# Modulated transformer layer with two gated feed-forward blocks around attention

A Trainium2 kernel in Tile, and a series of changes to it. Each change is traced through the code, then its result is given.

The kernel runs a gated feed-forward block, an attention mixer and a second gated feed-forward block, each modulated by a conditioning vector. Most matrix products split both operands into a high and a low part and use three matmuls, and the up products of the latent rows are arranged as seven block products over sums such as `S1` to `S4`. The 128 context rows go through a separate generator, `ctx_ffn`, whose steps are emitted by `tick` between the main products. All products share the eight `[P, 512]` tiles of pool `ps`, each one full bank by the PSUM page of the Trainium skill, while weights pass through five `raw` slots and the `op` slots. Dependencies follow the order of the code, and a tile waits for a slot of its tag until the last reader of an earlier tile is done.

## The inputs

The reference program's inputs, by name, type and shape:

~~~text
x_prompt: float32 [1, 128, 1024]
x_sample: float32 [1, 1024, 1024]
cache_k: float32 [1, 1, 128, 2, 128]
cache_v: float32 [1, 1, 128, 2, 128]
c: float32 [1, 1024]
c_ctx: float32 [1024]
w_mod: float32 [1, 1024, 9216]
b_mod: float32 [1, 9216]
ln_g: float32 [1, 3, 1024]
ln_b: float32 [1, 3, 1024]
ffn1_w1: float32 [1, 1024, 5632]
ffn1_w2: float32 [1, 2816, 1024]
w_in: float32 [1, 1024, 4096]
q_norm_g: float32 [1, 128]
k_norm_g: float32 [1, 128]
pool_w: float32 [1, 4, 128, 128]
pool_scale: float32 [1, 512]
w_up_attn: float32 [1, 1024, 1024]
w_up_pool: float32 [1, 512, 1024]
w_out: float32 [1, 1024, 1024]
ffn2_w1: float32 [1, 1024, 5632]
ffn2_w2: float32 [1, 2816, 1024]
~~~

## The kernel

This version passes the check below. Parts that the changes do not touch are left out, as marked.

~~~python
from collections import deque
from contextlib import ExitStack
from functools import partial
import concourse.bass as bass
import concourse.tile as tile
from concourse import mybir
from concourse._compat import with_exitstack
from concourse.masks import make_identity
F32 = mybir.dt.float32
F32R = mybir.dt.float32r
BF16 = mybir.dt.bfloat16
AF = mybir.ActivationFunctionType
ALU = mybir.AluOpType
AX = mybir.AxisListType
P = 128
D = 1024
KC = 8
NF = 22
G = 3
GT = 384
NT = 1152
HD = 128
ALPHA = 2.0 ** 0.25
EPS = 1e-6
SCALE = float(HD) ** -0.5
WINDOWS = (2, 4, 8, 16)
CTX0 = 8
LAT0 = 8 + 128 + 16
PW = LAT0 + 1024 + 8
LAT, CTX = 0, 1
LAG = 3
DVE_KC = (1, 4, 6)
LATE = 3
ORDER = "SSSTVTVTV"
class Layer:
    def __init__(self, tc, a, ctx):
# ... lines 37 to 40 left out
        self.const = ep(tc.tile_pool(name="const", bufs=1))
        self.ph = self.xs = self.hs = None
        self.feed = ep(tc.tile_pool(name="feed", bufs=1))
        self.mods = iter(())
        self.ps = ep(tc.tile_pool(name="ps", bufs=8, space=bass.MemoryType.PSUM))
        self.dram = ep(tc.tile_pool(name="dram", bufs=1, space=bass.MemoryType.DRAM))
    def name(self, s):
        self.n += 1
        return f"{s}_{self.n}"
    def add_side(self, gen):
        self.side.append(gen)
    def tick(self, n=1):
        for _ in range(n):
            while self.side:
                try:
                    next(self.side[0])
                    break
                except StopIteration:
                    self.side.popleft()
    def flush(self):
        while self.side:
            self.tick()
    def bank(self):
        return self.ps.tile([P, 512], F32, tag="w", name=self.name("w"))
    def xslot(self, shape=(P, 2, GT)):
        return self.xs.tile(list(shape), F32R, tag="x", name=self.name("x"), bufs=12)
    def qslot(self):
        return self.hs.tile([P, 2, GT], F32, tag="q", name=self.name("q"), bufs=12)
    def kvslot(self, dt=F32R, shape=(P, 2, GT)):
        return self.hs.tile(list(shape), dt, tag="kv", name=self.name("kv"), bufs=12)
    def t(self, shape, tag, dt=F32, bufs=2, pool=None):
        return (pool or self.ph).tile(list(shape), dt, tag=tag, name=self.name(tag), bufs=bufs)
    def split(self, hi, lo, src):
        self.nc.scalar.activation(hi, src, AF.Copy)
        self.nc.vector.tensor_tensor(lo, src, hi.bitcast(F32), ALU.subtract)
    def load(self, out, src):
        self.last_load = self.nc.sync.dma_start(out, src).ins
    def raw_tile(self):
        return self.feed.tile([P, D], F32, tag="raw", name=self.name("raw"), bufs=5)
    def raw(self, src, n=D):
        r = self.raw_tile()[:, :n]
        self.load(r if len(src.shape) == 2 else r.rearrange("p (a b) -> p a b", a=src.shape[1]), src)
        return r
    def weight(self, src, n=D):
        r = self.raw(src, n)
        hi, lo = self.opnd()[:, :n], self.opnd()[:, :n]
        self.split(hi, lo, r)
        return hi, lo
    def mm3(self, out, lhs, rhs, start, stop):
        (lh, ll), (rh, rl) = lhs, rhs
        mm = partial(self.nc.tensor.matmul, skip_group_check=True)
        mm(out, lhsT=lh, rhs=rh, start=start, stop=False)
        mm(out, lhsT=lh, rhs=rl, start=False, stop=False)
        mm(out, lhsT=ll, rhs=rh, start=False, stop=stop)
    def transpose(self, out, src):
        self.nc.tensor.transpose(out, src, self.ident)
    def rows(self, t):
        return slice(t * P, (t + 1) * P)
    def setup(self):
        nc, a, c = self.nc, self.a, self.const
        self.sil_t = c.tile([P, 2, KC], F32, tag="silt", name="silt")
        nc.sync.dma_start(self.sil_t, a["c_t"])
        self.ones = c.tile([1, P], F32, tag="gr", name="ones", bufs=1)
        nc.vector.memset(self.ones, 1.0)
        self.sil = [c.tile([P, D], F32, tag=f"sil{cond}", name=f"sil{cond}") for cond in range(2)]
        nc.scalar.activation(self.sil_t, self.sil_t, AF.Silu)
        self.bmod = c.tile([P, 72], F32, tag="bmod", name="bmod")
        nc.gpsimd.dma_start(self.bmod, a["b_mod"])
        self.ident = c.tile([P, P], F32, tag="ident", name="ident")
        make_identity(nc, self.ident)
        self.mhalf = c.tile([P, 16], F32, tag="mhalf", name="mhalf")
        nc.gpsimd.memset(self.mhalf, -0.5)
        self.mod = c.tile([P, 2, 72], F32, tag="mod", name="mod")
        self.modulators = [c.tile([P, 2, 2, KC], F32, tag=f"md{i}", name=f"md{i}") for i in range(3)]
        dd = lambda s, n: self.dram.tile(list(s), F32, tag=n, name=n)
# ... lines 116 to 121 left out
    def spread(self, cond, rows):
        for h, row in enumerate(rows):
            b = self.bank()
            self.nc.tensor.matmul(b, lhsT=self.ones, rhs=row[:1], start=True, stop=True)
            self.nc.scalar.activation(self.sil[cond][:, h * 512 : (h + 1) * 512], b, AF.Silu)
    def head_chunk(self, src):
        tag = "b2" if self.chunks < 8 else "b1"
        self.chunks += 1
        w = self.pools[tag].tile([P, D], F32, tag=tag, name=self.name("wm"), bufs=12 if tag == "b2" else 8)
        self.load(w if len(src.shape) == 2 else w.rearrange("p (a b) -> p a b", a=src.shape[1]), src)
        return w
    def junk(self):
        if "tmp" in self.pools:
            return self.pools["tmp"].tile([P, D], BF16, tag="tmp", name=self.name("junk"), bufs=6)
        return self.t([P, D], "junk", dt=BF16, bufs=1)
    def mod_block(self, b, src):
        nc = self.nc
        w = self.raw(src)
        for cond in range(2):
# ... lines 141 to 145 left out
            yield
    def shift_scale(self, i, kind, cond, ks, m):
        b = self.bmod[:, (3 * i + kind) * KC + ks.start : (3 * i + kind) * KC + ks.stop]
        o = self.modulators[i][:, kind, cond, ks]
        if kind == 0:
            self.nc.vector.tensor_tensor(o, m, b, ALU.add)
        else:
            self.nc.vector.scalar_tensor_tensor(o, m, 1.0, b, ALU.add, ALU.add)
# ... lines 154 to 184 left out
    def mod_part(self, part):
        for b in range(part * KC, (part + 1) * KC):
            yield from self.mod_block(b, self.a["w_mod"][b - 2 * KC])
        nc, c = self.nc, self.const
        i, kind = divmod(part, 3)
        cols = slice(part * KC, (part + 1) * KC)
        for cond in range(2):
            m, b = self.mod[:, cond, cols], self.bmod[:, cols]
            if kind < 2:
                self.shift_scale(i, kind, cond, slice(0, KC), m)
            else:
                gt = c.tile([P, KC], F32, tag="gt", name=self.name("gt"), bufs=2)
                nc.vector.tensor_tensor(gt, m, b, ALU.add)
                if i != 1:
                    nc.vector.tensor_scalar(gt, gt, 0.5, None, ALU.mult)
                b = self.bank()
                nc.tensor.transpose(b[:KC, :P], gt, self.ident)
                gr = c.tile([KC, P], F32, tag="gr", name=self.name("gr"), bufs=1)
                nc.scalar.activation(gr, b[:KC, :P], AF.Copy)
                nc.gpsimd.dma_start(self.gate_d[i][cond], gr)
        yield
    def modulate(self, slot, src, i, kc, g, m=None):
        m = self.raw_tile()[:, :GT] if m is None else m
        if g == 0:
            self.modulated(m[:, :P], src[:, :P], i, CTX, kc)
            self.modulated(m[:, P:], src[:, P:], i, LAT, kc)
        else:
            self.modulated(m, src, i, LAT, kc)
        self.split(slot[:, 0, :], slot[:, 1, :], m)
    def x_early(self, src, i, out, wait):
        t = lambda tag, n: self.pools["xr"].tile([P, n], F32, tag=tag, name=self.name(tag), bufs=2)
        def load(q):
            r = t("xr", 768)
            self.nc.gpsimd.dma_start(r.rearrange("p (a b) -> p a b", a=3), src[0][:, :, q * 256 : (q + 1) * 256])
            return r
# ... lines 220 to 244 left out
    def norm_consts(self, i, pool):
        nc, a = self.nc, self.a
        lg = self.t([P, D], "lg", bufs=1, pool=pool)
        lb = self.t([P, D], "lb", bufs=1, pool=pool)
        with self.tc.issue_after(self.last_load):
            nc.sync.dma_start(lg, a["ln_g"][i].partition_broadcast(P))
            nc.sync.dma_start(lb, a["ln_b"][i].partition_broadcast(P))
        return lg, lb
    def norm_gates(self, i, pool):
        out = []
        for cond in range(2):
            t = self.t([P, D], f"gate{cond}", bufs=1, pool=pool)
            flat = self.gate_d[i][cond].rearrange("k p -> (k p)")
            self.nc.sync.dma_start(t, flat.partition_broadcast(P))
            out.append(t)
        return out
    def residual_norm(self, g, acc, *args):
        for j in range(3):
            yield from self.norm_tile(3 * g + j, (acc[0][j], acc[1][j]), *args)
# ... lines 264 to 288 left out
    def open_pools(self, stack, name, tags):
        tile_pool = lambda t: self.tc.tile_pool(name=f"{name}_{t}", bufs=1, reuse_waits="tile")
        self.pools = {t: stack.enter_context(tile_pool(t)) for t in tags}
        self.ph = None
    def opnd(self):
        self.n_op += 1
        if "op2" in self.pools and self.n_op % 4 == 0:
            return self.pools["op2"].tile([P, 1024], F32R, tag="op2", name=self.name("op"), bufs=2)
        return self.pools["op"].tile([P, 1024], F32R, tag="op", name=self.name("op"), bufs=self.op_bufs)
    def tsum(self):
        return self.pools["ts"].tile([P, 2, 512], F32, tag="ts", name=self.name("ts"), bufs=2)
    def tmp(self):
        return self.pools["tmp"].tile([P, 512], F32, tag="tmp", name=self.name("tmp"), bufs=6)
    def pc(self, dt=F32):
        bufs = 8 if "xm" in self.pools else 12
        return self.pools["pc"].tile([P, 512], dt, tag="pc", name=self.name("pc"), bufs=bufs)
    def xm(self, dt=F32):
        return self.pools["xm"].tile([P, 512], dt, tag="xm", name=self.name("xm"), bufs=4)
    def part_place(self, tag, bufs):
        return self.pools[tag].tile([P, 2, 512], F32R, tag=tag, name=self.name(tag), bufs=bufs)
    def parted(self, src, tag, bufs, t=None):
        t = self.part_place(tag, bufs) if t is None else t
        self.split(t[:, 0, :], t[:, 1, :], src)
        return t[:, 0, :], t[:, 1, :]
    def wide(self, src, n=1024):
        if n == 512:
            o = self.opnd()
            hi, lo = o[:, :512], o[:, 512:]
        else:
            hi, lo = self.opnd(), self.opnd()
        self.split(hi, lo, src)
        return hi, lo
    def flat(self, t):
        return t.rearrange("p a b -> p (a b)")
    def modulated(self, out, src, i, cond, kc):
        md = self.modulators[i]
        self.nc.scalar.activation(
            out, src, AF.Identity, bias=md[:, 0, cond, kc : kc + 1], scale=md[:, 1, cond, kc : kc + 1]
        )
    def piece_place(self, n, kc):
        if n == 0 and "b2" not in self.pools:
            return self.xm()
        if n == 0 and (kc >= 4 or "xm" in self.pools):
            return self.pools["b2"].tile([P, 512], F32, tag="b2", name=self.name("xp"), bufs=12)
        return self.pc()
    def piece_input(self, n, kc):
        m = self.piece_place(n, kc)
        self.nc.sync.dma_start(m, self.a["x_l"][n, kc])
        self.modulated(m, m, 0, LAT, kc)
        return m
    def piece_dram(self, n, kc):
        src = self.x2_d[1 + n][:, :, kc * P : (kc + 1) * P]
        if n == 0:
            r = self.raw(src, 512)
        else:
            r = self.pools["b2"].tile([P, 512], F32, tag="b2", name=self.name("xr"), bufs=12)
            self.nc.gpsimd.dma_start(r.rearrange("p (a b) -> p a b", a=4), src)
        b = self.bank()
        for t in range(4):
            self.transpose(b[:, t * P : (t + 1) * P], r[:, t * P : (t + 1) * P])
        m = self.piece_place(n, kc)
        self.modulated(m, b, 2, LAT, kc)
        return m
    def first_operand(self, piece, kc):
        m = piece(0, kc)
        self.first.append(m)
        self.A["A11" if kc < 4 else "A12"].append(self.parted(m, "ax", 8))
    def open_early(self, right):
        right.close()
        tile_pool = lambda t: self.tc.tile_pool(name=f"up2_{t}", bufs=1, side="right", reuse_waits="tile")
        for t in ("ax", "xm"):
            self.pools[t] = right.enter_context(tile_pool(t))
        self.begin_operands()
        def gen():
            for kc in range(KC):
                self.first_operand(self.piece_dram, kc)
                yield
            yield from self.ctx_whole_dram()
        self.add_side(gen())
    def begin_operands(self):
        self.first = []
        self.A = {n: [] for n in ("A11", "A12", "A22", "S1", "S2", "S3", "S4")}
    def sum_operands(self, piece, k):
        tt = self.nc.vector.tensor_tensor
        s, r = piece(1, k), piece(1, k + 4)
        tt(s, s, r, ALU.add)
        self.A["S1"].append(self.parted(s, "b1", 8))
        return s, r
    def next_operand(self, k, s, r):
        self.nc.vector.tensor_tensor(s, s, self.first[k], ALU.subtract)
        self.A["S2"].append(self.parted(s, "b1", 8))
    def last_operands(self, k, s, r):
        tt = self.nc.vector.tensor_tensor
        x = self.first[k + 4]
        tt(x, x, s, ALU.subtract)
        early = self.part_place("b2", 12) if "xm" in self.pools else None
        self.A["S4"].append(self.parted(x, "b2", 12))
        tt(s, r, s, ALU.subtract)
        self.A["S3"].append(self.parted(s, "b2", 12, early))
        self.A["A22"].append(self.parted(r, "b2", 12))
    def ctx_whole_input(self):
        self.xf = [self.tmp() for _ in range(2)]
        for h, x in enumerate(self.xf):
            self.nc.sync.dma_start(x, self.a["x_c"][h])
            for k in range(4):
                js, kc = slice(k * P, (k + 1) * P), 4 * h + k
                self.modulated(x[:, js], x[:, js], 0, CTX, kc)
    def ctx_parts_input(self):
        self.xc = [(self.pc(F32R), self.pc(F32R)) for _ in range(2)]
        for h in range(2):
            m = self.pc()
            self.nc.sync.dma_start(m, self.a["x_c"][h])
            for k in range(4):
                js = slice(k * P, (k + 1) * P)
                self.modulated(m[:, js], m[:, js], 0, CTX, 4 * h + k)
            self.split(self.xc[h][0], self.xc[h][1], m)
    def ctx_whole_dram(self):
        self.xf = []
        for h in range(2):
            r = self.raw(self.x2_d[0][:, h * 512 : (h + 1) * 512], 512)
            b = self.bank()
            x = self.xm()
            self.xf.append(x)
            js = [slice(j * P, (j + 1) * P) for j in range(4)]
            for j in js:
                self.transpose(b[:, j], r[:, j])
            for k, j in enumerate(js):
                self.modulated(x[:, j], b[:, j], 2, CTX, 4 * h + k)
            yield
    def ctx_parts_dram(self):
        self.xc = []
        for x in self.xf:
            hi, lo = self.xm(F32R), self.pc(F32R)
            self.split(hi, lo, x)
            self.xc.append((hi, lo))
    def ctx_up(self, b, w, kc, n, whole):
        ks = slice(kc % 4 * P, (kc % 4 + 1) * P)
        if whole:
            r = self.raw(w, 2 * n)
            for s in range(2):
                self.nc.tensor.matmul(
                    b[s][:, :n], lhsT=self.xf[kc // 4][:, ks], rhs=r[:, s * n : (s + 1) * n],
                    start=kc == 0, stop=kc == KC - 1,
                )
                yield
            return
        hi, lo = self.wide(self.raw(w, 2 * n), 2 * n)
        xh, xl = self.xc[kc // 4]
        for s in range(2):
            ns = slice(s * n, (s + 1) * n)
            self.mm3(b[s][:, :n], (xh[:, ks], xl[:, ks]), (hi[:, ns], lo[:, ns]), kc == 0, kc == KC - 1)
            yield
    def ctx_ffn(self, i, x, w1c, w1t, w2):
        nc = self.nc
        whole, parts = x
        if whole:
            whole()
        yield
        acc = None
        for c in range(6):
            n = 256 if c == 5 else 512
            banks = [self.bank(), self.bank()]
            if c == 1:
                parts()
            for kc in range(KC):
                yield from self.ctx_up(banks, w1t[kc] if c == 5 else w1c[c, kc], kc, n, c == 0)
            h = self.tmp() if c == 0 else self.pc()
            nc.scalar.activation(h[:, :n], banks[0][:, :n], AF.Silu)
            nc.vector.tensor_tensor(h[:, :n], h[:, :n], banks[1][:, :n], ALU.mult)
            yield
            if acc is None:
                acc = [self.bank(), self.bank()]
            b = self.bank()
            for j in range(n // P):
                self.transpose(b[:, j * P : (j + 1) * P], h[:, j * P : (j + 1) * P])
            hh, hl = self.pc(F32R), self.pc(F32R)
            self.split(hh[:, :n], hl[:, :n], b[:, :n])
            yield
            for j in range(n // P):
                f = 4 * c + j
                js = slice(j * P, (j + 1) * P)
                hi, lo = self.wide(self.raw(w2[f]))
                for d in range(2):
                    ds = slice(d * 512, (d + 1) * 512)
                    self.mm3(acc[d], (hh[:, js], hl[:, js]), (hi[:, ds], lo[:, ds]), f == 0, f == NF - 1)
                    yield
        for d in range(2):
            o = self.pc()
            nc.scalar.activation(o, acc[d], AF.Copy)
            nc.gpsimd.dma_start(self.fc_d[i][:, d * 512 : (d + 1) * 512], o)
            yield
    def up_unit(self, b, name, w, k, start, stop):
        ks = slice(k * P, (k + 1) * P)
        self.mm3(b, (w[0][:, ks], w[1][:, ks]), self.A[name][k], start, stop)
    def up_prod(self, b, name, w, start, ticks=1):
        for k in range(4):
            self.up_unit(b, name, w, k, start and k == 0, k == 3)
        self.tick(ticks)
        if name in ("A12", "S2", "A22"):
            next(self.mods, None)
    def keep_h(self, m, n, h, h_d):
        f, kh = m % 11, m // 11
        self.nc.gpsimd.dma_start(h_d[f // 2][:, 2 * kh + n, f % 2, :], h)
    def h_sums(self, m, h1, h2, h_d):
# ... lines 493 to 496 left out
        g, j = divmod(m - 11, 2)
        r = self.raw(h_d[g][:, 0:2, j, :])
        s2, s1 = r[:, :512], r[:, 512:]
        tt(s1, s1, h2, ALU.add)
        tt(s2, s1, s2, ALU.subtract)
        nc.gpsimd.dma_start(h_d[g][:, 4:6, j, :], r.rearrange("p (a b) -> p a b", a=2))
        for w, h in ((6, h1), (7, h2)):
            s = self.pc()
            tt(s, h, s2, ALU.subtract)
            nc.gpsimd.dma_start(h_d[g][:, w, j, :], s)
    def up_pair(self, m, w1, h_d):
        nc = self.nc
        add, sub = (partial(nc.vector.tensor_tensor, op=o) for o in (ALU.add, ALU.subtract))
        halves = lambda t: (t[:, :512], t[:, 512:])
        ra, rb = self.raw(w1[2 * m]), self.raw(w1[2 * m + 1])
        (b11, b21), (b12, b22) = halves(ra), halves(rb)
        hi, lo = self.wide(ra)
        Y = self.bank()
        self.up_prod(Y, "A11", (hi[:, :512], lo[:, :512]), True)
        s1 = self.tmp()
        nc.scalar.activation(s1, Y, AF.Copy)
        yield
        t = self.tsum()
        sub(t[:, 0, :], b12, b11)
        sub(t[:, 1, :], b22, t[:, 0, :])
        t12 = self.wide(self.flat(t))
        Z = self.bank()
        self.up_prod(Z, "A12", (hi[:, 512:], lo[:, 512:]), True, 1 + self.spare * (m < 10))
        add(s1, Z, s1)
        nc.scalar.activation(s1, s1, AF.Silu)
        yield
        w22 = self.wide(b22, 512)
        X = self.bank()
        self.up_prod(X, "S1", [halves(w)[0] for w in t12], True)
        s5 = self.tmp()
        nc.scalar.activation(s5, X, AF.Copy)
        yield
        sub(b11, t[:, 1, :], b11)
        sub(b21, b21, t[:, 1, :])
        t34 = self.wide(ra)
        self.up_prod(Y, "S2", [halves(w)[1] for w in t12], False)
        u2 = self.tmp()
        nc.scalar.activation(u2, Y, AF.Copy)
        yield
        self.up_prod(X, "S4", w22, False)
        add(u2, X, u2)
        nc.vector.tensor_tensor(u2, u2, s1, ALU.mult)
        self.keep_h(m, 0, u2, h_d)
        yield
        self.up_prod(Y, "S3", [halves(w)[0] for w in t34], False)
        add(s5, Y, s5)
        yield
        self.up_prod(Y, "A22", [halves(w)[1] for w in t34], False)
        sa = self.tmp()
        nc.scalar.activation(sa, Y, AF.Silu)
# ... lines 552 to 555 left out
    def lead_half(self, w1, ab, p, row):
        return w1[2 * p + ab][:, row * 512 : (row + 1) * 512]
    def lead_prod(self, b, name, w, start):
        for k in range(4):
            self.up_unit(b, name, w, k, start and k == 0, k == 3)
    def lead_first(self, w1, norm):
        W = [self.wide(self.raw(self.lead_half(w1, 0, p, 0), 512), 512) for p in range(4)]
        Y = []
        for p in range(4):
            if p == 2:
                for _ in norm:
                    pass
            Y.append(self.bank())
            self.lead_prod(Y[p], "A11", W[p], True)
        return Y
    def lead(self, w1, h_d, piece, make, Y=None):
        nc = self.nc
        add, sub = (partial(nc.vector.tensor_tensor, op=o) for o in (ALU.add, ALU.subtract))
        copy = lambda out, b: nc.scalar.activation(out, b, AF.Copy)
        R = range(4)
        half = partial(self.lead_half, w1)
        part = lambda ab, p, row: self.raw(half(ab, p, row), 512)
        prod = self.lead_prod
        def ready(kc):
            make(kc)
            self.first_operand(piece, kc)
        def second(p, b, whole):
            if whole:
                prod(b, "A12", W2[p], True)
            add(s1[p], b, s1[p])
            nc.scalar.activation(s1[p], s1[p], AF.Silu)
        S = []
        begun = Y is not None
        if not begun:
            ready(0)
            W = [self.wide(part(0, p, 0), 512) for p in R]
            Y = [self.bank() for p in R]
            for kc in range(4):
                ready(kc + 1)
                if kc == 2:
                    W2 = [self.wide(part(0, p, 1), 512) for p in R]
                for p in R:
                    self.up_unit(Y[p], "A11", W[p], kc, kc == 0, kc == 3)
            s1 = [self.tmp() for p in R]
            for p in R:
                copy(s1[p], Y[p])
            Z = [self.bank() for p in range(2)]
            for k in range(4):
                if k < 3:
                    ready(5 + k)
                if k >= 2:
                    S += [self.sum_operands(piece, j) for j in (2 * k - 4, 2 * k - 3)]
                for p in range(2):
                    self.up_unit(Z[p], "A12", W2[p], k, k == 0, k == 3)
            for p in R:
                second(p, Z[p] if p < 2 else self.bank(), p >= 2)
        else:
            W2 = [self.wide(part(0, p, 1), 512) for p in R]
            s1 = [self.tmp() for p in R]
            for p in R:
                copy(s1[p], Y[p])
            for p in R:
                second(p, self.bank(), True)
        ts = [self.tsum() for _ in range(2)]
        T = [ts[p // 2][:, p % 2, :] for p in R]
        X, s5 = [], []
        def first_sum(p):
            r = self.raw_tile()
            for ab in range(2):
                self.load(r[:, ab * 512 : (ab + 1) * 512], half(ab, p, 0))
            sub(T[p], r[:, 512:], r[:, :512])
        if begun:
            for p in R:
                first_sum(p)
            W = [self.wide(T[p], 512) for p in R]
            self.tick(18)
            self.first = [piece(0, k) for k in R]
            X = [self.bank() for _ in range(2)]
            for k in R:
                S.append(self.sum_operands(piece, k))
                for p in range(2):
                    self.up_unit(X[p], "S1", W[p], k, k == 0, k == 3)
            for p in (2, 3):
                X.append(self.bank())
                prod(X[p], "S1", W[p], True)
                if p == 2:
                    self.first += [piece(0, 4 + k) for k in R]
            for k in R:
                self.next_operand(k, *S[k])
        else:
            for p in R:
                first_sum(p)
            W = [self.wide(T[p], 512) for p in R]
            self.tick(18)
            for p in R:
                X.append(self.bank())
                prod(X[p], "S1", W[p], True)
                self.next_operand(p, *S[p])
        for p in R:
            r = part(1, p, 1)
            sub(T[p], r, T[p])
            prod(Y[p], "S2", self.wide(T[p], 512), False)
            self.last_operands(p, *S[p])
        for p in R:
            s5.append(self.pc())
            copy(s5[p], X[p])
            u2 = self.tmp()
            copy(u2, Y[p])
            prod(X[p], "S4", self.wide(part(1, p, 1), 512), False)
            add(u2, X[p], u2)
            nc.vector.tensor_tensor(u2, u2, s1[p], ALU.mult)
            self.keep_h(p, 0, u2, h_d)
        for p in R:
            r = part(0, p, 0)
            sub(r, T[p], r)
            prod(Y[p], "S3", self.wide(r, 512), False)
            add(s5[p], Y[p], s5[p])
            r = part(0, p, 1)
            sub(r, r, T[p])
            prod(Y[p], "A22", self.wide(r, 512), False)
            sa = self.tmp()
            nc.scalar.activation(sa, Y[p], AF.Silu)
            nc.vector.tensor_tensor(s5[p], s5[p], sa, ALU.mult)
            self.keep_h(p, 1, s5[p], h_d)
            if p == 0:
                self.tick(5)
    def up(self, w1, h_d):
        cur = self.up_pair(4, w1, h_d)
        next(cur), next(cur)
        for m in range(4, NF):
            nxt = self.up_pair(m + 1, w1, h_d) if m + 1 < NF else iter(())
            for _ in range(3):
                next(cur)
            next(nxt, None)
            next(cur)
            next(nxt, None)
            next(cur)
            cur = nxt
    def down(self, i, w2, h_d, norms, order, half, last):
# ... lines 695 to 697 left out
        ops = lambda: self.pools["so"].tile([P, 1024], F32R, tag="so", name=self.name("so"), bufs=12 if last else 6)
        where = {"M1": 0, "M2": 2, "M4": 3, "M6": 4, "M5": 5, "M3": 6, "M7": 7}
        chain = [None] * len(groups)
        def left(name, g):
            c = groups[g][1]
            r = self.pools["sr"].tile([P, 1024], F32, tag="sr", name=self.name("sr"), bufs=4 if last else 3)[:, : c * 512]
            self.load(r.rearrange("p (a b) -> p a b", a=c), h_d[g][:, where[name], :c, :])
            hi, lo = ops()[:, : c * 512], ops()[:, : c * 512]
            self.split(hi, lo, r)
            return hi, lo
        def weights(f, c, kh, cols):
            r = self.raw_tile()
            for j in range(c):
                self.load(r[:, j * 512 : (j + 1) * 512], w2[11 * kh + f + j][:, cols * 512 : (cols + 1) * 512])
            return r[:, : c * 512]
        def right(name, g):
# ... lines 714 to 730 left out
            return hi, lo
        def unit(b, S, T, c, j, first, end, cols=slice(0, 512)):
            js = lambda k: slice(k * 512 + j * P, k * 512 + (j + 1) * P)
            for k in range(c):
                ks = slice(k * 512 + cols.start, k * 512 + cols.stop)
                self.mm3(b, (S[0][:, js(k)], S[1][:, js(k)]), (T[0][:, ks], T[1][:, ks]), first and k == 0, end and k == c - 1)
        whole, split = (1, 1, 1, 1), (1, 1, 1, 2)
        def product(name, acc, start, done, tail=2, ticks=1, parts=whole):
            kept = []
            n = len(groups)
            for pos, g in enumerate([n - 1] + list(range(n - 1))):
                c = groups[g][1]
                S, T = left(name, g), right(name, g)
# ... lines 744 to 759 left out
        Y = [self.bank() for _ in range(4)]
        X = [self.bank() for _ in range(4)]
# ... lines 762 to 768 left out
        def done2(j):
            copy(y2[j][:, 0, :], Y[j])
            self.add_side(norm(half[1] + j, y2[j]))
        product("M4", Y, False, done2)
        product("M3", X, False, lambda j: add(y1[j][:, 1, :], X[j], y1[j][:, 1, :]), ticks=3)
        Z = [self.bank() for _ in range(4)]
        def done1(j):
            add(y1[j][:, 0, :], Z[j], y1[j][:, 0, :])
            self.add_side(norm(half[0] + j, y1[j]))
        finish = []
        def begin():
            for j in range(4):
                finish.append(norm.last(half[0] + j, y1[j], split[j]))
                yield
        def done_last(j, b, k):
            while len(finish) <= j:
                self.tick()
            finish[j](b, k)
# ... lines 787 to 794 left out
    def ctx_sum(self, i):
        y = self.t([P, 2, 512], "yc", bufs=1, pool=self.pools["in"])
        with self.tc.issue_after(self.last_load):
            self.nc.sync.dma_start(self.flat(y), self.fc_d[i])
        return y
    def norms(self, i, res_of, dst):
# ... lines 801 to 807 left out
        def residual(t):
            if not last_stage(i):
                res = self.t([P, D], "res", bufs=2, pool=self.pools["in"])
                nc.gpsimd.dma_start(res, res_of(t))
                return res
            res = self.t([P, D], "tc", bufs=6, pool=self.pools["tc"])
            with self.tc.issue_after(self.last_load):
                nc.sync.dma_start(res, res_of(t))
            return res
        def small(n, bufs=2):
            return self.t([P, 1], n, bufs=bufs, pool=self.pools.get("sm"))
        def last(t, y, parts):
            tt, stt, ts = nc.vector.tensor_tensor, nc.vector.scalar_tensor_tensor, nc.vector.tensor_scalar
            res = residual(t)
# ... lines 822 to 854 left out
        def norm(t, y):
# ... lines 856 to 862 left out
            nc.vector.scalar_tensor_tensor(y, res, ALPHA, y, ALU.mult, ALU.add, accum_out=mu)
            nc.vector.tensor_scalar(mu, mu, -1.0 / D, None, ALU.mult)
            nc.scalar.activation(res, y, AF.Square, bias=mu, accum_out=rs)
            nc.gpsimd.tensor_scalar(rs, rs, 1.0 / D, EPS, ALU.mult, ALU.add)
# ... lines 867 to 874 left out
    def ffn(self, i, head, res_of, dst, order, half, beside=None, begun=None):
# ... lines 876 to 878 left out
        with ExitStack() as st:
            self.spare = 0 if begun else 1
            if begun:
                keep, Y, below = begun
                st.callback(below)
                self.open_pools(st, "up" + s, ("op2", "ts", "b1", "tmp", "pc", "b2"))
                self.pools.update(keep)
            else:
                Y = None
                self.op_bufs = 8
                self.open_pools(st, "up" + s, ("tmp", "pc", "op", "ts", "b1", "ax", "b2"))
                self.begin_operands()
            piece, make, ctx_x, mods = head()
            context = self.ctx_ffn(i // 2, ctx_x, a["w1c_" + s], a["w1t_" + s], a["w2_" + s])
            self.add_side(context)
            self.lead(a["w1_" + s], h_d, piece, make, Y)
            self.mods = mods
            self.up(a["w1_" + s], h_d)
# ... lines 897 to 901 left out
        with ExitStack() as st:
            self.open_pools(st, "down" + s, ("tc", "xr", "y", "in", "so", "op", "sr", "rest") if i == 0 else ("op", "tc", "rest", "y", "so", "sr", "in", "sm"))
            self.op_bufs = 6 if i == 0 else 12
            self.ph = self.pools["rest"]
            self.down(i // 2, a["w2_" + s], h_d, lambda: self.norms(i, res_of, dst), order, half, last_stage(i))
    def head_input(self):
        nc, a = self.nc, self.a
        def mods():
            for part in range(2, 5):
                yield from self.mod_part(part)
        self.chunks = 0
        rows = [self.pc() for _ in range(4)]
        for h, row in enumerate(rows):
            nc.sync.dma_start(row[:1], a["c_rows"][h // 2][:, h % 2 * 512 : (h % 2 + 1) * 512])
        def make(kc):
            if kc == 0:
                self.spread(0, rows[:2])
            self.mod_head(kc)
            if kc == 0:
                self.spread(1, rows[2:])
        return self.piece_input, make, (self.ctx_whole_input, self.ctx_parts_input), mods()
    def head_dram(self):
        return self.piece_dram, lambda kc: None, (None, self.ctx_parts_dram), self.mod_part(8)
    def x2_of(self, t):
        return self.x2_d[0] if t == 0 else self.x2_d[1 + (t - 1) // 4][:, (t - 1) % 4]
    def down_unit(self, acc, w, lhs, j, first, last):
        js = slice(j * P, (j + 1) * P)
        for part, wi, f, l in ((0, 0, first, False), (0, 1, False, False), (1, 0, False, last)):
            for h in range(2):
                self.nc.tensor.matmul(
                    acc[h][j], lhsT=lhs[:, part, js], rhs=w[wi][:, h * 512 : (h + 1) * 512], start=f, stop=l
                )
    def group_down(self, units, lhs, twice=0):
        acc = [[self.bank() for _ in range(3)] for _ in range(2)]
        n = units.shape[0]
        for kc in range(n):
            w = self.weight(units[kc])
            self.tick(2 if kc < twice else 1)
            for j in range(3):
                self.down_unit(acc, w, lhs[kc], j, kc == 0, kc == n - 1)
        return acc
    def mixer_in(self, first, pool):
# ... lines 944 to 946 left out
        self.kc_T = pool.tile([P, 2, P], F32, tag="kcT", name="kcT")
        self.vc = [pool.tile([P, 256], F32R, tag=f"vc{i}", name=f"vc{i}") for i in range(2)]
        with tc.tile_pool(name="pq", bufs=2, reuse_waits="tile") as pq:
            self.ph = pq
            qg = pq.tile([P, 2, HD], F32, tag="qg", name="qg", bufs=1)
# ... lines 952 to 957 left out
            ck = pq.tile([P, 2, P], F32, tag="kvs", name="ck")
            nc.sync.dma_start(ck, a["cache_k"])
            self.split(self.kT[0][0][:, :, :P], self.kT[0][1][:, :, :P], ck)
            cv = pq.tile([P, 256], F32, tag="kvs", name="cv")
            nc.sync.dma_start(cv, a["cache_v"])
            self.split(self.v[0][0][:, 0, :], self.v[0][1][:, 0, :], cv)
            xT = first
            for g in range(G):
# ... lines 966 to 971 left out
    def rope_table(self, t, w, qg, pq):
        nc = self.nc
        cs = self.t([P, 2, 64], "cs", pool=pq)
        nc.scalar.dma_start(cs, self.a["rope"][:, t])
        tb = self.t([P, 4, 64], "tb", pool=pq)
        for k, (trig, half) in enumerate(((0, 0), (1, 1), (1, 0), (0, 1))):
            nc.gpsimd.tensor_tensor(tb[:, k, :], cs[:, trig, :], qg[:, w, half * 64 : half * 64 + 64], ALU.mult)
        return tb
    def rms_scale(self, ss, n, scale):
        nc = self.nc
        r = self.t([P, 8], "rr")
        nc.gpsimd.tensor_scalar(r[:, :n], ss, 1.0 / HD, EPS, ALU.mult, ALU.add)
        nc.gpsimd.tensor_tensor(r[:, :n], r[:, :n], self.mhalf[:, :n], ALU.pow)
        if scale != 1.0:
            nc.gpsimd.tensor_scalar(r[:, :n], r[:, :n], scale, None, ALU.mult)
        return r[:, :n]
    def rope(self, x, o, tb, nh, pq):
        nc = self.nc
        bc = lambda k: tb[:, k, :].unsqueeze(1).broadcast_to([P, nh, 64])
        x1, x2 = x[:, :, :64], x[:, :, 64:]
        for dst, y1, y2, k, op in ((o[:, :, :64], x1, x2, 0, ALU.subtract), (o[:, :, 64:], x1, x2, 2, ALU.add)):
            tt = self.t([P, 8, 64], "rt", pool=pq, bufs=1)[:, :nh, :]
            nc.vector.tensor_tensor(dst, y1, bc(k), ALU.mult)
            nc.vector.tensor_tensor(tt, y2, bc(k + 1), ALU.mult)
            nc.vector.tensor_tensor(dst, dst, tt, op)
# ... lines 997 to 1039 left out
    def queries(self, g, acc, qg, pq):
# ... lines 1041 to 1067 left out
        yield from self.staggered(chain, turn)
    def feature_block(self, w, xT, paced=True):
        wh, wl = self.weight(w)
        acc = self.bank()
# ... lines 1072 to 1105 left out
        def gate(d):
            sg = self.t([P, 2, GT], "sg")
            for s in range(2):
                acc = self.feature_block(a["w_gate"][2 * d + s], xT, d > (3 if g + 1 == G else 0))
                nc.scalar.activation(sg[:, s, :], acc[:, :GT], AF.Sigmoid)
            nc.gpsimd.dma_start(self.sg_d[g][d], sg.rearrange("p a b -> p (a b)"))
# ... lines 1112 to 1129 left out
            def late():
                for i in range(4 - LATE, 4):
                    pin(i)
                    yield
            self.late = late()
    def pooling(self, pool):
        nc, a = self.nc, self.a
        pwh, pwl = self.weight(a["pool_w"], 4 * P)
        psc = pool.tile([P, 4], F32, tag="psc", name="psc")
        nc.sync.dma_start(psc, a["pool_scale"])
        edge = pool.tile([P, 4, 16], F32, tag="edge", name="edge")
# ... lines 1141 to 1221 left out
    def scores(self, t, hp, s, qh, ql):
# ... lines 1223 to 1225 left out
        S = []
# ... lines 1227 to 1245 left out
    def probs(self, s, pr, pT):
        for c in range(G):
            b = self.bank()
            for j in range(3):
                self.transpose(b[:, j * P : (j + 1) * P], pr[:, c, j * P : (j + 1) * P])
            ph, pl = pT[c]
            self.split(ph[:, :, s, :], pl[:, :, s, :], b[:, :GT].rearrange("p (j t) -> p j t", j=3))
            yield
# ... lines 1254 to 1271 left out
    def attention(self, pool):
# ... lines 1273 to 1289 left out
        V = nothing
        for n in range(n2 + LAG + 2):
# ... lines 1292 to 1294 left out
            S = T = nothing
            if n < n2:
                S = self.scores(*pairs[k], s, st[k][0], st[k][1])
            m = n - LAG
            if 0 <= m < n2:
# ... lines 1300 to 1302 left out
                T = self.probs(sm, pr.pop(m), st[km][2])
            m = n - LAG - 2
            if m >= 0 and m % 2 == 0:
                V = self.values(*pairs[m // 2], st.pop(m // 2)[2])
# ... lines 1307 to 1346 left out
    def run(self):
# ... lines 1348 to 1351 left out
        def beside():
            self.xs = right.enter_context(tc.tile_pool(name="xs", bufs=1, side="right", reuse_waits="tile"))
# ... lines 1354 to 1360 left out
        Y = self.mixer(x, right)
        def below(*_):
            right.close()
            mix.close()
        self.ffn(2, self.head_dram, self.x2_of, lambda t: a["y"][self.rows(t)], None, (1, 5), begun=(self.pools, Y, below))
    def mixer(self, x, right):
        tc, a = self.tc, self.a
        with tc.tile_pool(name="pin", bufs=1, reuse_waits="tile") as pool, tc.tile_pool(
            name="hs", bufs=1, reuse_waits="tile"
        ) as self.hs:
            self.pin = [pool.tile([P, PW], F32, tag=f"pin{i}", name=f"pin{i}") for i in range(4)]
            self.q = [[self.qslot() for _ in range(4)] for _ in range(G)]
            with tc.tile_pool(name="mix", bufs=1, reuse_waits="tile") as mix:
                self.mix = mix
                def mods():
                    for part in (5, 6):
                        yield from self.mod_part(part)
                self.mods = mods()
                self.mixer_in(x, mix)
                with tc.tile_pool(name="at", bufs=1, reuse_waits="tile") as ap:
                    self.ph = ap
                    self.attention(ap)
            with tc.tile_pool(name="uo", bufs=1, reuse_waits="tile") as ap:
# ... lines 1384 to 1399 left out
def last_stage(i):
    return i == 2
@with_exitstack
def layer_kernel(ctx: ExitStack, tc: tile.TileContext, a):
    Layer(tc, a, ctx).run()
_OUTS = {"y": (NT, D), "new_k": (P, 256), "new_v": (P, 256)}
# ... lines 1406 to 1409 left out
    def cols(w, nb):
        k = w.shape[0] // P
        return con(w.reshape(k, P, nb, P).transpose(2, 1, 0, 3)).reshape(nb, P, k * P)
    def paired(w):
        b = cols(w, w.shape[1] // P)
        n = b.shape[0] // 2
        return con(b.reshape(2, n, P, -1).transpose(1, 0, 2, 3)).reshape(2 * n, P, -1)
    def chunks(w, at, n, width):
        b = w.reshape(KC, P, 2, -1)[..., at : at + n * width].reshape(KC, P, 2, n, width)
        return con(b.transpose(3, 0, 1, 2, 4)).reshape(n, KC, P, 2 * width)
# ... lines 1420 to 1476 left out
def kernel(**inputs):
# ... lines 1478 to 1481 left out
    a = {k: nc.dram_tensor(k, v.shape, F32, kind="ExternalInput").ap() for k, v in arrays.items()}
    for k, shape in _OUTS.items():
        a[k] = nc.dram_tensor(k, shape, F32, kind="ExternalOutput").ap()
# ... lines 1485 to 1495 left out
~~~

## The check

Each version is built for the chip and then run in the instruction-level simulator with its race detector on. The run must end, and the outputs must be finite and agree with the reference within bounds. A version can fail by a data race (a PSUM bank conflict among them), a semaphore race, a deadlock, NaN or inf, wrong values, a read of memory that it has not written, or a refusal by the build. The simulator fills memory that was never written with NaN and refuses most reads of bytes that still belong to an earlier tile. Tile gives a tile its slot at its first write; tiles of one tag take their slots in the order in which the code first writes them, while other ready work may be reordered; a deadlock over slots is found when the kernel is built.

## Change 1, to the kernel above

~~~diff
--- before.py
+++ after.py
@@ -627,8 +627,8 @@
         if begun:
             for p in R:
                 first_sum(p)
+            self.tick(9)
             W = [self.wide(T[p], 512) for p in R]
-            self.tick(18)
             self.first = [piece(0, k) for k in R]
             X = [self.bank() for _ in range(2)]
             for k in R:
@@ -645,11 +645,8 @@
         else:
             for p in R:
                 first_sum(p)
-            W = [self.wide(T[p], 512) for p in R]
-            self.tick(18)
-            for p in R:
                 X.append(self.bank())
-                prod(X[p], "S1", W[p], True)
+                prod(X[p], "S1", self.wide(T[p], 512), True)
                 self.next_operand(p, *S[p])
         for p in R:
             r = part(1, p, 1)
~~~

The change builds each `wide(T[p], 512)` inside the `first_sum` loop and drops `tick(18)` in the not-begun branch of `lead`, and puts `tick(9)` before `W` in the begun branch. Two things are to be checked: whether the eight `ps` banks cover `Y`, `X`, the `piece_dram` banks and the context's `banks`, and whether the six `tmp` slots suffice with the later-started `xf` tiles.

In the begun branch `Y` holds four of the eight `ps` slots from `lead_first` until its `A22` products. `tick(9)` runs the context's first `yield` and eight `ctx_up` steps, two per `kc`, so `banks` stays open after four of eight blocks; the `Silu` that reads it is step 18. After `sum_operands(piece, 0)`, the first `up_unit` calls give `X[0]` and `X[1]` slots: 4 + 2 + 2 = 8.

`sum_operands(piece, 1)` then needs a bank for the `transpose` in `piece_dram`. `X` and `Y` wait for `S1` and `S2` operands made from that transpose. `banks` waits for blocks 4 to 7, which start at `tick(5)` in the last loop. Their `raw` loads stand behind four for `piece(0, 4 + k)`, which wait for later banks, and behind an `S4` weight in the fifth slot. That weight cannot be split, since `W` and the `S2` operands fill six `op` and two `op2` slots.

The `tmp` slots suffice: the other branch starts `xf` after every `s1` and `u2` of `lead` has its last reader. The bank circle never opens.

Verdict: it deadlocks.

Result: the version deadlocked.

~~~text
DeadlockException: Deadlock detected!
Tile w_3308_17235 (needed by I-17236, InstMatmult from kernel.py::96) is waiting for a slot of tag 'w' of pool 'ps' (bufs=8); all of that tag's slots are held by w_3238_16913, w_3239_16926, w_3252_16984, w_3253_16997, w_3276_17137, w_3277_17138, w_3298_17203, w_3299_17204.
Tile raw_3372_17539 (needed by I-17540, InstDMACopy from kernel.py::77) is waiting for a slot of tag 'raw' of pool 'feed' (bufs=5); all of that tag's slots are held by raw_3329_17330, raw_3332_17339, raw_3335_17348, raw_3338_17357, raw_3368_17515.
Tile op_3369_17517 (needed by I-17518, InstActivation from kernel.py::74) is waiting for a slot of tag 'op' of pool 'mix_op' (bufs=6); all of that tag's slots are held by op_3282_17155, op_3283_17158, op_3284_17161, op_3347_17398, op_3352_17427, op_3357_17456.
[cut]
~~~

## Change 2, to the kernel above

~~~diff
--- before.py
+++ after.py
@@ -337,12 +337,7 @@
         self.modulated(m, m, 0, LAT, kc)
         return m
     def piece_dram(self, n, kc):
-        src = self.x2_d[1 + n][:, :, kc * P : (kc + 1) * P]
-        if n == 0:
-            r = self.raw(src, 512)
-        else:
-            r = self.pools["b2"].tile([P, 512], F32, tag="b2", name=self.name("xr"), bufs=12)
-            self.nc.gpsimd.dma_start(r.rearrange("p (a b) -> p a b", a=4), src)
+        r = self.raw(self.x2_d[1 + n][:, :, kc * P : (kc + 1) * P], 512)
         b = self.bank()
         for t in range(4):
             self.transpose(b[:, t * P : (t + 1) * P], r[:, t * P : (t + 1) * P])
@@ -363,7 +358,7 @@
             for kc in range(KC):
                 self.first_operand(self.piece_dram, kc)
                 yield
-            yield from self.ctx_whole_dram()
+            yield from self.ctx_x_dram()
         self.add_side(gen())
     def begin_operands(self):
         self.first = []
@@ -402,25 +397,18 @@
                 js = slice(k * P, (k + 1) * P)
                 self.modulated(m[:, js], m[:, js], 0, CTX, 4 * h + k)
             self.split(self.xc[h][0], self.xc[h][1], m)
-    def ctx_whole_dram(self):
-        self.xf = []
+    def ctx_x_dram(self):
+        self.xc = [(self.xm(F32R), self.xm(F32R)) for _ in range(2)]
         for h in range(2):
-            r = self.raw(self.x2_d[0][:, h * 512 : (h + 1) * 512], 512)
+            m = self.raw(self.x2_d[0][:, h * 512 : (h + 1) * 512], 512)
             b = self.bank()
-            x = self.xm()
-            self.xf.append(x)
             js = [slice(j * P, (j + 1) * P) for j in range(4)]
             for j in js:
-                self.transpose(b[:, j], r[:, j])
+                self.transpose(b[:, j], m[:, j])
             for k, j in enumerate(js):
-                self.modulated(x[:, j], b[:, j], 2, CTX, 4 * h + k)
-            yield
-    def ctx_parts_dram(self):
-        self.xc = []
-        for x in self.xf:
-            hi, lo = self.xm(F32R), self.pc(F32R)
-            self.split(hi, lo, x)
-            self.xc.append((hi, lo))
+                self.modulated(m[:, j], b[:, j], 2, CTX, 4 * h + k)
+            self.split(self.xc[h][0], self.xc[h][1], m)
+            yield
     def ctx_up(self, b, w, kc, n, whole):
         ks = slice(kc % 4 * P, (kc % 4 + 1) * P)
         if whole:
@@ -440,18 +428,17 @@
             yield
     def ctx_ffn(self, i, x, w1c, w1t, w2):
         nc = self.nc
-        whole, parts = x
-        if whole:
-            whole()
+        if x:
+            x[0]()
         yield
         acc = None
         for c in range(6):
             n = 256 if c == 5 else 512
             banks = [self.bank(), self.bank()]
-            if c == 1:
-                parts()
+            if x and c == 1:
+                x[1]()
             for kc in range(KC):
-                yield from self.ctx_up(banks, w1t[kc] if c == 5 else w1c[c, kc], kc, n, c == 0)
+                yield from self.ctx_up(banks, w1t[kc] if c == 5 else w1c[c, kc], kc, n, x and c == 0)
             h = self.tmp() if c == 0 else self.pc()
             nc.scalar.activation(h[:, :n], banks[0][:, :n], AF.Silu)
             nc.vector.tensor_tensor(h[:, :n], h[:, :n], banks[1][:, :n], ALU.mult)
@@ -603,12 +590,14 @@
             for k in range(4):
                 if k < 3:
                     ready(5 + k)
-                if k >= 2:
-                    S += [self.sum_operands(piece, j) for j in (2 * k - 4, 2 * k - 3)]
+                if k == 0:
+                    self.tick(1)
                 for p in range(2):
                     self.up_unit(Z[p], "A12", W2[p], k, k == 0, k == 3)
+                self.tick(4)
             for p in R:
                 second(p, Z[p] if p < 2 else self.bank(), p >= 2)
+                S.append(self.sum_operands(piece, p))
         else:
             W2 = [self.wide(part(0, p, 1), 512) for p in R]
             s1 = [self.tmp() for p in R]
@@ -616,6 +605,7 @@
                 copy(s1[p], Y[p])
             for p in R:
                 second(p, self.bank(), True)
+            self.tick(18)
         ts = [self.tsum() for _ in range(2)]
         T = [ts[p // 2][:, p % 2, :] for p in R]
         X, s5 = [], []
@@ -628,7 +618,6 @@
             for p in R:
                 first_sum(p)
             W = [self.wide(T[p], 512) for p in R]
-            self.tick(18)
             self.first = [piece(0, k) for k in R]
             X = [self.bank() for _ in range(2)]
             for k in R:
@@ -646,7 +635,7 @@
             for p in R:
                 first_sum(p)
             W = [self.wide(T[p], 512) for p in R]
-            self.tick(18)
+            self.tick(1)
             for p in R:
                 X.append(self.bank())
                 prod(X[p], "S1", W[p], True)
@@ -921,7 +910,7 @@
                 self.spread(1, rows[2:])
         return self.piece_input, make, (self.ctx_whole_input, self.ctx_parts_input), mods()
     def head_dram(self):
-        return self.piece_dram, lambda kc: None, (None, self.ctx_parts_dram), self.mod_part(8)
+        return self.piece_dram, lambda kc: None, None, self.mod_part(8)
     def x2_of(self, t):
         return self.x2_d[0] if t == 0 else self.x2_d[1 + (t - 1) // 4][:, (t - 1) % 4]
     def down_unit(self, acc, w, lhs, j, first, last):
~~~

The change replaces the later context's whole-then-parts input with split `xm` tiles, loads every `piece_dram` through `raw`, and moves the ticks and `sum_operands` calls in `lead`. Two things are to be checked: whether the four `xm` slots hold `xc` once the `first_operand` pieces are done, and whether `mod_head` has written all context columns of `modulators` before `ctx_whole_input` reads them.

`xm` has `bufs=4`. In the early phase each `first_operand` piece takes one `xm` tile and `parted` reads it at once; the begun branch of `lead` rebuilds `self.first` in `b2`. `ctx_x_dram` follows the eighth piece and takes 2 × 2 = 4 `xm` tiles. With `b2` in the pools, `piece_place` gives no further `xm`, so the four slots hold `xc`.

For the first head, `modulators[0]` is filled through `make(kc)`, which calls `mod_head(kc)`; `mods` starts at part 2. `lead` calls `ready(0)` to `ready(4)`, then `ready(5)` at `k == 0`, then the new `self.tick(1)`. That tick enters `ctx_ffn` and runs `x[0]()`, which is `ctx_whole_input`. Before the first `yield` it calls `modulated` with `CTX` for `kc` 0 to 7, each call reading column `kc` of `md0` as bias and scale.

Columns 6 and 7 belong to `ready(6)` and `ready(7)`, emitted at `k` = 1 and 2. Dependencies follow code order, so those writes are placed behind the reads. The last blocks of `xf` take bias and scale from bytes of `md0` that nothing has written, and a chip would compute with whatever lay there.

Verdict: it reads memory that it has not written, or goes out of bounds.

Result: the version read memory that it had not written, or went out of bounds.

~~~text
RuntimeError: Attempt to read data for sbuf tensor md0_83 (id: 14) accessed memory that's uninitialized
~~~

## Change 3, to the kernel above

~~~diff
--- before.py
+++ after.py
@@ -337,12 +337,7 @@
         self.modulated(m, m, 0, LAT, kc)
         return m
     def piece_dram(self, n, kc):
-        src = self.x2_d[1 + n][:, :, kc * P : (kc + 1) * P]
-        if n == 0:
-            r = self.raw(src, 512)
-        else:
-            r = self.pools["b2"].tile([P, 512], F32, tag="b2", name=self.name("xr"), bufs=12)
-            self.nc.gpsimd.dma_start(r.rearrange("p (a b) -> p a b", a=4), src)
+        r = self.raw(self.x2_d[1 + n][:, :, kc * P : (kc + 1) * P], 512)
         b = self.bank()
         for t in range(4):
             self.transpose(b[:, t * P : (t + 1) * P], r[:, t * P : (t + 1) * P])
@@ -363,7 +358,7 @@
             for kc in range(KC):
                 self.first_operand(self.piece_dram, kc)
                 yield
-            yield from self.ctx_whole_dram()
+            yield from self.ctx_x_dram()
         self.add_side(gen())
     def begin_operands(self):
         self.first = []
@@ -390,9 +385,6 @@
         self.xf = [self.tmp() for _ in range(2)]
         for h, x in enumerate(self.xf):
             self.nc.sync.dma_start(x, self.a["x_c"][h])
-            for k in range(4):
-                js, kc = slice(k * P, (k + 1) * P), 4 * h + k
-                self.modulated(x[:, js], x[:, js], 0, CTX, kc)
     def ctx_parts_input(self):
         self.xc = [(self.pc(F32R), self.pc(F32R)) for _ in range(2)]
         for h in range(2):
@@ -402,32 +394,27 @@
                 js = slice(k * P, (k + 1) * P)
                 self.modulated(m[:, js], m[:, js], 0, CTX, 4 * h + k)
             self.split(self.xc[h][0], self.xc[h][1], m)
-    def ctx_whole_dram(self):
-        self.xf = []
+    def ctx_x_dram(self):
+        self.xc = [(self.xm(F32R), self.xm(F32R)) for _ in range(2)]
         for h in range(2):
-            r = self.raw(self.x2_d[0][:, h * 512 : (h + 1) * 512], 512)
+            m = self.raw(self.x2_d[0][:, h * 512 : (h + 1) * 512], 512)
             b = self.bank()
-            x = self.xm()
-            self.xf.append(x)
             js = [slice(j * P, (j + 1) * P) for j in range(4)]
             for j in js:
-                self.transpose(b[:, j], r[:, j])
+                self.transpose(b[:, j], m[:, j])
             for k, j in enumerate(js):
-                self.modulated(x[:, j], b[:, j], 2, CTX, 4 * h + k)
-            yield
-    def ctx_parts_dram(self):
-        self.xc = []
-        for x in self.xf:
-            hi, lo = self.xm(F32R), self.pc(F32R)
-            self.split(hi, lo, x)
-            self.xc.append((hi, lo))
+                self.modulated(m[:, j], b[:, j], 2, CTX, 4 * h + k)
+            self.split(self.xc[h][0], self.xc[h][1], m)
+            yield
     def ctx_up(self, b, w, kc, n, whole):
         ks = slice(kc % 4 * P, (kc % 4 + 1) * P)
         if whole:
+            x = self.xf[kc // 4][:, ks]
+            self.modulated(x, x, 0, CTX, kc)
             r = self.raw(w, 2 * n)
             for s in range(2):
                 self.nc.tensor.matmul(
-                    b[s][:, :n], lhsT=self.xf[kc // 4][:, ks], rhs=r[:, s * n : (s + 1) * n],
+                    b[s][:, :n], lhsT=x, rhs=r[:, s * n : (s + 1) * n],
                     start=kc == 0, stop=kc == KC - 1,
                 )
                 yield
@@ -440,18 +427,17 @@
             yield
     def ctx_ffn(self, i, x, w1c, w1t, w2):
         nc = self.nc
-        whole, parts = x
-        if whole:
-            whole()
+        if x:
+            x[0]()
         yield
         acc = None
         for c in range(6):
             n = 256 if c == 5 else 512
             banks = [self.bank(), self.bank()]
-            if c == 1:
-                parts()
+            if x and c == 1:
+                x[1]()
             for kc in range(KC):
-                yield from self.ctx_up(banks, w1t[kc] if c == 5 else w1c[c, kc], kc, n, c == 0)
+                yield from self.ctx_up(banks, w1t[kc] if c == 5 else w1c[c, kc], kc, n, x and c == 0)
             h = self.tmp() if c == 0 else self.pc()
             nc.scalar.activation(h[:, :n], banks[0][:, :n], AF.Silu)
             nc.vector.tensor_tensor(h[:, :n], h[:, :n], banks[1][:, :n], ALU.mult)
@@ -599,16 +585,17 @@
             s1 = [self.tmp() for p in R]
             for p in R:
                 copy(s1[p], Y[p])
-            Z = [self.bank() for p in range(2)]
+            Z = self.bank()
             for k in range(4):
                 if k < 3:
                     ready(5 + k)
-                if k >= 2:
-                    S += [self.sum_operands(piece, j) for j in (2 * k - 4, 2 * k - 3)]
-                for p in range(2):
-                    self.up_unit(Z[p], "A12", W2[p], k, k == 0, k == 3)
+                if k == 0:
+                    self.tick(1)
+                self.up_unit(Z, "A12", W2[0], k, k == 0, k == 3)
+                self.tick(4)
             for p in R:
-                second(p, Z[p] if p < 2 else self.bank(), p >= 2)
+                second(p, self.bank() if p else Z, p > 0)
+                S.append(self.sum_operands(piece, p))
         else:
             W2 = [self.wide(part(0, p, 1), 512) for p in R]
             s1 = [self.tmp() for p in R]
@@ -616,6 +603,7 @@
                 copy(s1[p], Y[p])
             for p in R:
                 second(p, self.bank(), True)
+            self.tick(18)
         ts = [self.tsum() for _ in range(2)]
         T = [ts[p // 2][:, p % 2, :] for p in R]
         X, s5 = [], []
@@ -628,7 +616,6 @@
             for p in R:
                 first_sum(p)
             W = [self.wide(T[p], 512) for p in R]
-            self.tick(18)
             self.first = [piece(0, k) for k in R]
             X = [self.bank() for _ in range(2)]
             for k in R:
@@ -646,7 +633,7 @@
             for p in R:
                 first_sum(p)
             W = [self.wide(T[p], 512) for p in R]
-            self.tick(18)
+            self.tick(1)
             for p in R:
                 X.append(self.bank())
                 prod(X[p], "S1", W[p], True)
@@ -921,7 +908,7 @@
                 self.spread(1, rows[2:])
         return self.piece_input, make, (self.ctx_whole_input, self.ctx_parts_input), mods()
     def head_dram(self):
-        return self.piece_dram, lambda kc: None, (None, self.ctx_parts_dram), self.mod_part(8)
+        return self.piece_dram, lambda kc: None, None, self.mod_part(8)
     def x2_of(self, t):
         return self.x2_d[0] if t == 0 else self.x2_d[1 + (t - 1) // 4][:, (t - 1) % 4]
     def down_unit(self, acc, w, lhs, j, first, last):
~~~

The change moves the modulation of `xf` into `ctx_up`, gives the later context split `xm` tiles, interleaves context ticks with the `A12` products, and keeps one early `Z` bank. Two things are to be checked: whether `mod_head(kc)` precedes each `ctx_up` that modulates block `kc`, and whether the eight `ps` banks cover `Y`, `Z`, the context's `banks` and the later `X`.

In the first head, `ready(kc)` calls `mod_head(kc)` before `first_operand`. `tick(1)` after `ready(5)` now emits only the two `x_c` loads. Each `ctx_up` yields twice, so a `tick(4)` covers two blocks: 0 and 1 after `ready(5)`, 2 and 3 after `ready(6)`, 4 and 5 after `ready(7)`, then 6 and 7. Every modulation stands behind the call for its own column, and its read depends on that write. `x and c == 0` reaches each block once; the later head passes `None` and uses `xc`.

During those steps `Y` holds 4 banks, `Z` 1 and `banks` 2, which is 7 of 8. `second` then reads `Z`, and its three other banks are each read by `add(s1[p], b, s1[p])`. After 1 + 16 context steps, the later `tick(1)` is step 18, whose `Silu` and multiply read both `banks`; `h` takes a `tmp` slot that `xf` has left. Four `X` banks then join `Y` for exactly 8, and all four are read before the context opens `acc`. In the begun branch `tick(18)` completes the same 18 steps before any piece or `X` needs a bank.

Verdict: it passes the check.

Result: the version passed the check.

## Change 4, on top of change 3

~~~diff
--- before.py
+++ after.py
@@ -603,7 +603,7 @@
                 copy(s1[p], Y[p])
             for p in R:
                 second(p, self.bank(), True)
-            self.tick(18)
+            self.tick(9)
         ts = [self.tsum() for _ in range(2)]
         T = [ts[p // 2][:, p % 2, :] for p in R]
         X, s5 = [], []
@@ -615,6 +615,7 @@
         if begun:
             for p in R:
                 first_sum(p)
+            self.tick(9)
             W = [self.wide(T[p], 512) for p in R]
             self.first = [piece(0, k) for k in R]
             X = [self.bank() for _ in range(2)]
@@ -632,11 +633,8 @@
         else:
             for p in R:
                 first_sum(p)
-            W = [self.wide(T[p], 512) for p in R]
-            self.tick(1)
-            for p in R:
                 X.append(self.bank())
-                prod(X[p], "S1", W[p], True)
+                prod(X[p], "S1", self.wide(T[p], 512), True)
                 self.next_operand(p, *S[p])
         for p in R:
             r = part(1, p, 1)
~~~

The change divides the begun branch's `tick(18)` into two `tick(9)` calls, and in the other branch builds each `wide(T[p], 512)` within the `first_sum` loop without the `tick(1)`. Two things are to be checked: whether the begun branch's context frees its `banks` before `piece` and `X` need theirs, and whether the other branch's context frees its `banks` before four `X` banks join `Y`.

In the begun branch the first `tick(9)` runs the opening `yield` and the eight `ctx_up` steps of blocks 0 to 3. `tsum` and `first_sum` follow and use no bank. The second `tick(9)` runs the eight steps of blocks 4 to 7 and the step whose `Silu` and multiply read both `banks`. Both slots return before `piece` and `X` take theirs.

In the other branch 1 + 16 context steps are emitted, and the reading step moves to `tick(5)`, so `banks` stays open. `Y` 4, `banks` 2, `X[0]` and `X[1]` make 8, and `X[2]` waits. Nothing that finishes `X[0]` needs `X[2]`: `next_operand` and `last_operands` work from `S` and `self.first`, `S2` adds into `Y`, `S4` adds into `X[0]`, and `add(u2, X[p], u2)` is its last reader. This ready work may run ahead.

Its slots exist. Eight `b1` slots hold the four `S1` and four `S2` operands, and twelve `b2` slots hold the three operands that each `last_operands` call makes. The waiting operands of `T[2]` and `T[3]` and four for `S2` leave two of eight `op` for `S4`; four `s1` leave two of six `tmp` for `u2`, since `xf` is read out. `X[0]` and `X[1]` therefore hand their banks to `X[2]` and `X[3]`.

Verdict: it passes the check.

Result: the version passed the check.

## Change 5, on top of change 3

~~~diff
--- before.py
+++ after.py
@@ -507,7 +507,7 @@
         sub(t[:, 1, :], b22, t[:, 0, :])
         t12 = self.wide(self.flat(t))
         Z = self.bank()
-        self.up_prod(Z, "A12", (hi[:, 512:], lo[:, 512:]), True, 1 + self.spare * (m < 10))
+        self.up_prod(Z, "A12", (hi[:, 512:], lo[:, 512:]), True, 1 + self.spare * (m < 15))
         add(s1, Z, s1)
         nc.scalar.activation(s1, s1, AF.Silu)
         yield
@@ -520,7 +520,7 @@
         sub(b11, t[:, 1, :], b11)
         sub(b21, b21, t[:, 1, :])
         t34 = self.wide(ra)
-        self.up_prod(Y, "S2", [halves(w)[1] for w in t12], False)
+        self.up_prod(Y, "S2", [halves(w)[1] for w in t12], False, 1 + self.spare)
         u2 = self.tmp()
         nc.scalar.activation(u2, Y, AF.Copy)
         yield
~~~

The change gives `up_pair` more side ticks when `spare` is set: the second `A12` tick lasts until `m` reaches 15, and `S2` takes two ticks for every pair. Two things are to be checked: whether the eight `op` slots cover `w22`, `t34`, the next pair's operands and the added `ctx_up` operands, and whether the `ps` banks suffice with the context's `acc` and `banks` advancing sooner.

`spare` is 1 only without `begun`, where `op_bufs` is 8. The context has at most two `op` tiles open: `ctx_up` and the `w2` loop emit every reader of `hi` and `lo` within two steps, before the next `wide`. More ticks replace that pair sooner but do not enlarge it. Before the `S2` units, `t12`, `w22`, `t34` and the context need 2 + 1 + 2 + 2 = 7. At the next pair's `A12` the old `t34`, the new `hi` and `lo`, the new `t12` and the context need 2 + 2 + 2 + 2 = 8. The ticks come after the `A12` units, so `hi` and `lo` already have their last readers when the context asks again.

A pair holds `Y` until `A22`, `X` from `S1` to `S4`, and `Z` for one product. With the next pair's `Y` and `Z` the peak is 3 banks. The context holds `acc` and `banks`, 4 at most, and `b` follows the reads of `banks`. That is 7 of 8 at any pace. The bank that `mod_part` takes for a gate is the eighth; its copy into `gr` follows at once, and the `next(self.mods, None)` calls keep their places. When the context ends early, `tick` pops it and `while self.side` stops.

Verdict: it passes the check.

Result: the version passed the check.
